# A change to a kernel

A Trainium2 kernel in Tile. Each change is traced through the code before it is run; then its result is given, and at the end why.

## The inputs

From the reference program:

~~~python
D_MODEL = 1024
BATCH = 1
SEQ = 256
DEPTH = 2
NORM_EPS = 1e-6
GLA_HEADS = 4
GLA_DV = D_MODEL // 8
GLA_DK = GLA_DV // 2
GLA_LOWRANK = 16
GLA_TAU = 16.0
GLA_CHUNK = 64
NSA_HEADS = 8
NSA_KV_GROUPS = 2
NSA_HEAD_DIM = D_MODEL // 16
CMP_BLOCK = 32
CMP_STRIDE = 16
CMP_HIDDEN = 4 * NSA_HEAD_DIM
SEL_BLOCK = 64
N_SELECT = 8
WINDOW = 512
Q_BLOCK = 128
D_INNER = 2 * D_MODEL
SSM_HEAD_DIM = 64
SSM_HEADS = D_INNER // SSM_HEAD_DIM
SSM_GROUPS = 4
SSM_STATE = 128
CONV_K = 4
SSM_CHUNK = 64
CONV_CH = D_INNER + 2 * SSM_GROUPS * SSM_STATE
FFN_DENSE = ((8 * D_MODEL // 3 + 127) // 128) * 128
N_EXPERTS = 8
TOP_K = 2
FFN_EXPERT = 7 * D_MODEL // 2
N_EVEN = (DEPTH + 1) // 2
N_ODD = DEPTH // 2
HYB_SPLITS = (GLA_HEADS * GLA_DK, GLA_HEADS * GLA_DK, GLA_HEADS * GLA_DV, GLA_LOWRANK, GLA_HEADS * GLA_DV,
              NSA_HEADS * NSA_HEAD_DIM, 6 * NSA_KV_GROUPS * NSA_HEAD_DIM, 3 * NSA_HEADS)
HYB_IN = sum(HYB_SPLITS)
SSM_SPLITS = (D_INNER, CONV_CH, SSM_HEADS)
def setup_inputs(seed=0):
    out = dict(first_inputs(seed))
    for name, value in second_inputs(seed + 1).items():
        if name != "x":
            out[name + "_2"] = value
    return out
def setup_inputs(seed=0):
    import zlib
    import numpy as np
    out = dict(_drawn_inputs(seed))
    spreads = {}
    factors = {'gla_gk_bias': 5.784,
     'gla_out_norm': 2.71,
     'nsa_cmp_pe': 5.432,
     'dense_mod_b': 3.024,
     'ssm_conv_b': 5.208,
     'ssm_d': 3.36,
     'moe_mod_b': 2.785,
     'norm1_g_2': 3.643,
     'ev_conv_b_2': 8.0,
     'ev_ln_g_2': 7.684,
     'ev_ln_b_2': 8.0,
     'ev_lq1_2': 6.696,
     'ev_lk1_2': 8.0,
     'ev_lq2_2': 8.0,
     'ev_lk2_2': 8.0,
     'ev_subln_g_2': 6.443,
     'od_hy_short_b_2': 8.0,
     'od_hy_b1_2': 8.0,
     'od_hy_freq1_2': 8.0,
     'od_hy_b2_2': 8.0,
     'od_hy_freq2_2': 8.0,
     'od_dn_alog_f_2': 8.0,
     'od_dn_dtb_f_2': 6.907,
     'od_dn_dtb_b_2': 3.666,
     'od_dn_norm_g_2': 8.0}
    for name, (base, spread) in spreads.items():
        noise = np.random.default_rng([zlib.crc32(name.encode()), seed]).standard_normal(out[name].shape)
        drawn = base * np.exp(spread * noise) if base else spread * noise
        out[name] = jnp.asarray(drawn.astype(out[name].dtype))
    for name, factor in factors.items():
        out[name] = (out[name] * factor).astype(out[name].dtype)
    return out
~~~

## The kernel

This version passes the check below. Parts that the changes do not touch are left out, as marked.

~~~python
import math
from contextlib import ExitStack, contextmanager
import numpy as np
import concourse.bass as bass
import concourse.tile as tile
from concourse import mybir
F32 = mybir.dt.float32
F32R = mybir.dt.float32r
I32 = mybir.dt.int32
AF = mybir.ActivationFunctionType
OP = mybir.AluOpType
AX = mybir.AxisListType.X
# ... lines 13 to 108 left out
def nsa_consts():
# ... lines 110 to 121 left out
    c.add("blk", (r == np.arange(4)[None, :]))
# ... lines 123 to 165 left out
def delta_consts():
# ... lines 167 to 170 left out
    while b < 128:
        blk = ((s // b) % 2 == 0) & ((t // b) == (s // b) + 1)
        c.add(f"off{b}", blk)
        c.add(f"oft{b}", blk.T)
# ... lines 175 to 178 left out
    I = {k: np.asarray(v) for k, v in I.items()}
    A = {}
# ... lines 181 to 282 left out
TAPJ = (30, 30, 30, 0)
TAPA, TAPB = (4, 8, 12, 16), (15, 15, 15, 15)
XTRA = {"hyb": (1, 0, 0), "ssm": (2, 0, 0), "ev": (0, 0, 0)}
class K:
    def __init__(self, tc, A, at, ctx):
        self.tc, self.nc, self.A, self.at = tc, tc.nc, A, at
        nc = self.nc
        pool = lambda name, bufs, **kw: ctx.enter_context(tc.tile_pool(reuse_waits="tile", name=name, bufs=bufs, **kw))
        self.cst = pool("cst", 1)
# ... lines 292 to 302 left out
        self.cols_t = self.cst.tile([128, A["cols"].shape[1]], F32, name="cols_t")
        nc.sync.dma_start(self.cols_t, A["cols"])
        self.kb = self.cst.tile([128, A["k_base"].shape[1]], F32, name="kb")
        nc.sync.dma_start(self.kb, A["k_base"])
        rw = A["rows"]
        self.rows_t = self.cst.tile([128, rw.shape[1]], F32, name="rows_t")
        nc.gpsimd.dma_start(self.rows_t, bass.AP(tensor=rw.tensor, offset=rw.offset, ap=[[0, 128], [1, rw.shape[1]]]))
        self.ones = self.cst.tile([128, 128], F32, name="ones")
        nc.vector.memset(self.ones, 1.0)
        self.mhalf = self.cst.tile([128, 8], F32, name="mhalf")
# ... lines 313 to 364 left out
    def split(self, src, hi, lo, eng="act"):
        if eng == "act":
            self.nc.scalar.activation(hi, src, AF.Copy)
        else:
            self.nc.vector.tensor_copy(hi, src)
        self.nc.vector.tensor_tensor(lo, src, hi, op=OP.subtract)
# ... lines 371 to 426 left out
    def ws_streams(self, hs, ws, ps, apart):
        n = len(hs)
        order = list(range(n))[::-1]
        for group in ([[i] for i in order] if apart else [order]):
            for w, p in zip(ws, ps):
                hi, lo = (a.rearrange("p (k n) -> p k n", n=128) for a in w)
                mm = self.nc.tensor.matmul
                for k in range(8):
                    for i in group:
                        st = k == 0 and i == n - 1
                        mm(p[:, i], hi[:, k], hs[i][0][:, k], start=st, stop=False, skip_group_check=True)
                        mm(p[:, i], hi[:, k], hs[i][1][:, k], start=False, stop=False, skip_group_check=True)
                    for i in group:
                        mm(p[:, i], lo[:, k], hs[i][0][:, k], start=False, stop=k == 7, skip_group_check=True)
# ... lines 441 to 485 left out
    def ws_mm(self, p, wh, wl, h, l, start, stop):
        mm = self.nc.tensor.matmul
        mm(p, wh, h, start=start, stop=False, skip_group_check=True)
        mm(p, wh, l, start=False, stop=False, skip_group_check=True)
        mm(p, wl, h, start=False, stop=stop, skip_group_check=True)
# ... lines 491 to 506 left out
    def rstd(self, src, n, pool=None, eps=EPS, name="rstd"):
        nc = self.nc
        m = src.shape[-1]
        v = self.sm.tile([128, m], F32, name=name + "v")
        nc.vector.tensor_scalar(v, src, 1.0 / n, eps, op0=OP.mult, op1=OP.add)
# ... lines 512 to 514 left out
    def square_sums(self, x, ps=None):
        nc = self.nc
        pss = (ps or self.ps)("pss", (128, 2, 128))
        for k in range(8):
            for tt in range(2):
                c = slice(tt * 128, tt * 128 + 128)
                nc.tensor.matmul(pss[:, tt], x[:, k, c], x[:, k, c], start=k == 0 and tt == 0, stop=k == 7,
                                 skip_group_check=True)
# ... lines 523 to 528 left out
    def col_sums(self, p, sq, start=True, stop=True):
        sq = sq.rearrange("p i t -> p (i t)")
        n = p.shape[-1]
        for i in range(n):
            self.nc.tensor.matmul(p[:, i:i + 1], sq[:, i * 128:(i + 1) * 128], self.ones[:, 0:1],
                                  start=start and i == 0, stop=stop, skip_group_check=True)
# ... lines 535 to 563 left out
        nc.vector.tensor_tensor(ga, g, self.mod(key, "A"), op=OP.mult)
# ... lines 565 to 608 left out
        nc = self.nc
        t = self.hp.tile([128, 2, 1024], F32, name="xt", tag="big", bufs=2)
        (eng or nc.sync).dma_start(t, ap.rearrange("(t p) d -> p t d", p=128))
        for k2 in range(4):
            p = self.ps("ptr", (128, 2, 256))
            for j in range(2):
                for tt in range(2):
                    k = k2 * 2 + j
                    nc.tensor.transpose(p[:, j, tt * 128:(tt + 1) * 128], t[:, tt, k * 128:(k + 1) * 128], self.ident)
            nc.vector.tensor_copy(x[:, 2 * k2:2 * k2 + 2], p)
    def early_norm(self, ap, key, n):
        nc = self.nc
        r = self.raw(ap.rearrange("(t p) d -> p t d", p=128))
        hi, lo = (self.cp.tile([128, 8, 256], F32R, name=t, tag=t) for t in ("h_hi", "h_lo"))
        ss = self.sm.tile([128, 2], F32, name="sse")
        junk = self.hp.tile([128, 1024], F32, name="sqe", tag="macc0", bufs=1)
        for tt in range(2):
            nc.scalar.activation(junk, r[:, tt], AF.Square, accum_out=ss[:, tt:tt + 1])
        rs = self.rstd(ss, 1024, name="rse")
        for tt in range(2):
            nc.scalar.activation(r[:, tt], r[:, tt], AF.Copy, scale=rs[:, tt:tt + 1])
        A_, S_ = self.mod(key, "A", n), self.mod(key, "S", n)
        for k2 in range(4):
            p = self.ps("ptr", (128, 2, 256))
            t = self.hp.tile([128, 2, 256], F32, name="h_t", tag="h_t", bufs=2)
            for j in range(2):
                k = k2 * 2 + j
                for tt in range(2):
                    nc.tensor.transpose(p[:, j, tt * 128:(tt + 1) * 128], r[:, tt, k * 128:(k + 1) * 128], self.ident)
                nc.scalar.activation(t[:, j], p[:, j], AF.Identity, scale=A_[:, k:k + 1], bias=S_[:, k:k + 1])
            self.split(t, hi[:, 2 * k2:2 * k2 + 2], lo[:, 2 * k2:2 * k2 + 2])
        self.early = hi, lo
        yield
    def to_tok(self, x, evict, ps=None):
        nc = self.nc
        for tt in range(2):
            for n in range(2):
                p = (ps or self.ps)("ptr")
                for j in range(4):
                    nc.tensor.transpose(p[:, j * 128:(j + 1) * 128], x[:, n * 4 + j, tt * 128:(tt + 1) * 128], self.ident)
                evict(tt, n, p)
    def silu_cols(self, src, name):
        nc = self.nc
        t = self.cst.tile([128, 8], F32, name=name)
        nc.scalar.activation(t, src, AF.Tanh, scale=0.5)
        nc.vector.scalar_tensor_tensor(t, t, 1.0, src, op0=OP.add, op1=OP.mult)
        nc.vector.tensor_scalar(t, t, 0.5, None, op0=OP.mult)
        return t
    def silu_row(self, i, pool, **kw):
        nc = self.nc
        r = pool.tile([128, 1024], F32, name="srow", bufs=1, **kw)
        c = self.A["conds"]
        nc.gpsimd.dma_start(r, bass.AP(tensor=c.tensor, offset=c[i:i + 1].offset, ap=[[0, 128], [1, 1024]]))
        t = self.hp.tile([128, 1024], F32, name="macc0", bufs=1)
        nc.scalar.activation(t, r, AF.Tanh, scale=0.5)
        nc.vector.scalar_tensor_tensor(r, t, 1.0, r, op0=OP.add, op1=OP.mult)
        nc.scalar.activation(r, r, AF.Copy, scale=0.5)
        return r
    def ada(self, key, ap, bias, norm, rows, base, names, parts="SAg"):
        nc = self.nc
        for what in parts:
            m = "SAg".index(what)
            ts = [self.cst.tile([128, 8], F32, name=f"mod_{key}{what}{n}") for n in names]
            for c4 in range(4):
                r = self.ada_raw(ap[(base + m) * 4 + c4]).rearrange("p (j d) -> p j d", j=2)
                for j in range(2):
                    f = c4 * 2 + j
                    for t, s in zip(ts, rows):
                        junk = self.hp.tile([128, 1024], F32, name="macc0", bufs=1)
                        nc.vector.scalar_tensor_tensor(junk, r[:, j], 1.0, s, op0=OP.mult, op1=OP.mult,
                                                       accum_out=t[:, f:f + 1])
                if c4 < 3:
                    yield
            for t, n in zip(ts, names):
                b = bias[:, m * 8:m * 8 + 8]
                if what == "A":
                    nc.vector.scalar_tensor_tensor(t, t, 1.0, b, op0=OP.add, op1=OP.add)
                    nc.vector.tensor_tensor(t, t, norm, op=OP.mult)
                else:
                    nc.vector.tensor_tensor(t, t, b, op=OP.add)
# ... lines 689 to 695 stand in the diff
        return t
    def ada_pe(self, key, ap, bias, norm, blk, base, names, parts="SAg", ps=None):
        nc = self.nc
        for what in parts:
            m = "SAg".index(what)
            p = (ps or self.ps)("pada")
# ... lines 702 to 711 stand in the diff
            row = self.hp.tile([128, 512], F32, name="adar", tag="macc0", bufs=1)
            nc.scalar.activation(row, p, AF.Copy)
            pt = (ps or self.ps)("padt", (128, 4, 128))
            for j in range(4):
                nc.tensor.transpose(pt[:, j], row[:, j * 128:(j + 1) * 128], self.ident)
# ... lines 717 to 729 stand in the diff
        self.debt += self.rate if n is None else n
        while self.debt >= 1:
            self.debt -= 1
            while self.later and next(self.later[0], 1) is not None:
                self.later.pop(0)
    def settle(self):
        while self.mid:
            self.tick(1)
    def queue(self, gen):
        self.later.append(gen)
    def mod(self, key, what, n="l"):
        while (key, n, what) not in self.mods:
            self.tick(1)
        return self.mods[key, n, what]
    def out_proj(self, kts, ap, x, key, ahead=0, accs=None):
        nk = ap.shape[0] * 2
        accs = accs or [self.acc("oacc", (128, 2, 256)) for _ in range(4)]
        made = []
        for c in range(ap.shape[0]):
            while len(made) < min(nk, c * 2 + 2 + ahead):
                made.append(kts(len(made)))
            for j, (hi, lo) in enumerate(self.weights(ap[c])):
                kh, kl = made[c * 2 + j]
                for f in range(8):
                    m = slice(f * 128, f * 128 + 128)
                    self.ws_mm(accs[f // 2][:, f % 2], hi[:, m], lo[:, m], kh, kl,
                               c + j + f % 2 == 0, c * 2 + j == nk - 1)
            self.tick()
        for f in range(8):
            self.resid(x, f, accs[f // 2][:, f % 2], key)
    def resid(self, x, f, y, key):
        g = self.mod(key[0], "g", *key[1:])
        self.nc.vector.scalar_tensor_tensor(x[:, f], y, g[:, f:f + 1], x[:, f], op0=OP.mult, op1=OP.add)
    def load(self, pool, name, key, eng=None):
        a = self.A[key]
        t = pool.tile(list(a.shape), F32, name=name)
        (eng or self.nc.gpsimd).dma_start(t, a)
        return t
    def kload(self, pool, key, eng=None):
        t = self.load(pool, key, key, eng)
        def get(n):
            o, w = self.at[key][n]
            return t[:, o:o + w]
        return get
def swiglu_ffn(S, key, gu, down, x, gate):
    nc = S.nc
    with S.tc.tile_pool(reuse_waits="tile", name="ffn", bufs=5) as wp, S.extra(raw=2, hi=2, lo=2), \
            S.tc.tile_pool(reuse_waits="tile", name="ffng", bufs=1) as gp:
        g = S.raw_mod(x, key, gp, gp)
        h, hid = [], {}
        def hidden(f):
            a = wp.tile([128, 256], F32, name="act")
            if f < 2:
                t = gp.tile([128, 2, 256], F32, name="raw2", bufs=2)
                b = S.raw_pair(g, gu[f], t)
                nc.scalar.activation(a, t[:, 0], AF.Silu, bias=b[:, 0:1])
                nc.vector.scalar_tensor_tensor(a, t[:, 1], b[:, 1:2], a, op0=OP.add, op1=OP.mult)
            else:
                p = S.ps("pgu", (128, 2, 256))
                S.ws_pair(h[0], gu[f], p)
                nc.scalar.activation(a, p[:, 0], AF.Silu)
                nc.vector.tensor_tensor(a, a, p[:, 1], op=OP.mult)
            if f == 0:
                h.append(S.norm_mod(x, key, rb=g[2]))
            ah = wp.tile([128, 256], F32R, name="act_h")
            al = wp.tile([128, 256], F32R, name="act_l")
            S.split(a, ah, al)
            return ah, al
        S.out_proj(hidden, down, x, gate, 2)
def relu2_ffn(S, h, w1, w2, x, gate, key=None):
    nc = S.nc
    with S.tc.tile_pool(reuse_waits="tile", name="mlp", bufs=3) as wp, S.extra(raw=2, hi=2, lo=2):
        g = S.raw_mod(x, key, S.cp, wp) if h is None else None
        h, hid = [h] if h else [], {}
        def hidden(f):
            if f not in hid:
                a = wp.tile([128, 2, 256], F32, name="act2")
                if g and f < 4:
                    b = S.raw_pair(g, w1[f // 2], a)
                    for j in range(2):
# ... lines 810 to 824 left out
def relu2_ffn2(S, hs, w1, w2, xs, keys, then):
    mm = S.nc.tensor.matmul
    nc = S.nc
    with S.tc.tile_pool(reuse_waits="tile", name="mlp2", bufs=3) as wp, S.tc.tile_pool(reuse_waits="tile", name="mlph", bufs=8) as hpool, \
            S.extra(raw=3):
        for q in range(4):
# ... lines 831 to 846 left out
            for n in range(2):
                ps = [two("oacc", (128, 2, 256)) for _ in range(4)]
                one, two = two, one
                last = q == 3 and n == 1
# ... lines 851 to 854 left out
                for part in ([slice(1, 2), slice(0, 1)] if last else [slice(0, 2)]):
# ... lines 856 to 863 left out
                    for i in range(part.stop - 1, part.start - 1, -1):
                        for f in range(4):
                            S.resid(xs[i], n * 4 + f, ps[f][:, i], keys[i])
                        if last:
                            then(i)
def hybrid(S, h, x, gate):
    nc, tc, A = S.nc, S.tc, S.A
    mm = nc.tensor.matmul
    with ExitStack() as st:
        mp = st.enter_context(tc.tile_pool(reuse_waits="tile", name="hyb", bufs=1))
        wk = st.enter_context(tc.tile_pool(reuse_waits="tile", name="hybw", bufs=2))
# ... lines 875 to 903 left out
        blk = stkb[:, 1024:2048].rearrange("p (j o m) -> p j o m", j=2, o=16)
        nc.gpsimd.memset(blk[:, :, :, 30:32], 0.0)
# ... lines 906 to 909 left out
        for j in range(2):
            for g in range(2):
                src = bass.AP(tensor=stkb.tensor, offset=stk[:, j, g].offset, ap=[list(stk[:, j, g].ap[0]), [2, 16], [16, 15]])
                nc.vector.tensor_tensor(blk[:, j, :, g * 15:g * 15 + 15], src, pe[:, j * 16:(j + 1) * 16, None].to_broadcast([128, 16, 15]),
# ... lines 914 to 943 left out
        def to_o(out_r, b, w, p):
# ... lines 945 to 948 left out
            mm(oT[r // 2][b, r % 2, c], w, p, start=key not in begun, stop=True, skip_group_check=True)
            begun.add(key)
        def values(bi, qt, sc):
            vo = 128 * bi
            for ks in range(qt + 1):
                both = []
                for g in range(2):
                    pt = S.ps("ptp", (128, 4, 128))
                    for r in range(4):
                        nc.tensor.transpose(pt[:, r], sc[:, g * 4 + r, ks * 128:(ks + 1) * 128], S.ident)
                    pts = wk.tile([128, 4, 128], F32, name="pts", bufs=3)
                    nc.scalar.activation(pts, pt, AF.Copy)
# ... lines 961 to 969 left out
        for o2 in range(2):
            w1t = [S.raw(A["cmp_w1"][j, :, o2 * 2048:(o2 + 1) * 2048], nc.gpsimd).rearrange("p (a b) -> p a b", b=256) for j in range(2)]
            for o in range(8):
                for j in range(2):
                    mm(pc[j * 32:j * 32 + 32], blk[:, j, o2 * 8 + o], w1t[j][:, o], start=o2 + o == 0, stop=o2 + o == 8,
                       skip_group_check=True)
# ... lines 976 to 1009 left out
        for hh in range(2):
            nc.tensor.transpose(ph[:, hh], z[:, hh * 128:(hh + 1) * 128], S.ident[0:64, 0:64])
# ... lines 1012 to 1016 left out
        for g in range(2):
            for hh in range(2):
                mm(pkc[g * 64:(g + 1) * 64, :15], w2j[:, 0, hh], hc[:, hh, g * 15:(g + 1) * 15], start=hh == 0, stop=hh == 1)
# ... lines 1020 to 1022 left out
        for hh in range(2):
            for g in range(2):
                nc.vector.tensor_copy(rep[:, hh, g, :, :15], hc[:, hh, None, 32 + g * 15:47 + g * 15].to_broadcast([128, 4, 15]))
        vcp = []
        for g in range(2):
            pv = S.ps("pvc", (128, 64))
            for hh in range(2):
                mm(pv, rep[:, hh, g].rearrange("p a b -> p (a b)"), w2j[:, 1, hh], start=hh == 0, stop=hh == 1)
            vb = mp.tile([128, 4, 64], F32, name=f"vb{g}")
            for r in range(4):
                nc.vector.tensor_scalar(vb[:, r], pv, kn("blk")[:, r:r + 1], None, op0=OP.mult)
# ... lines 1034 to 1082 left out
        for tt in range(2):
            s = slice(tt * 128, tt * 128 + 128)
            for hh in range(4):
                b = slice((hh % 2) * 64, (hh % 2) * 64 + 64)
                mm(pa[hh % 2][:, tt, hh // 2], kd[b, hh // 2, s], qd[b, hh // 2, s], start=True, stop=True)
# ... lines 1088 to 1108 left out
        pt = S.ps("ptc", (128, 2, 2, 128))
        for g in range(2):
            for qt in range(2):
                nc.tensor.transpose(pt[:, g, qt], scc[:, qt, 4 * g:4 * g + 4].rearrange("p a b -> p (a b)"), S.ident)
        nc.scalar.activation(pct, pt, AF.Copy)
# ... lines 1114 to 1119 left out
        for tt in range(2):
            po = S.acc("po", (128, 4, 128))
            for hh in range(4):
                mm(po[:, hh], att[:, tt, hh % 2, hh // 2], v[:, tt, hh * 128:(hh + 1) * 128], start=hh == 0, stop=False, skip_group_check=True)
            for q in range(2):
# ... lines 1125 to 1127 left out
                for j in range(2):
                    mm(po[q * 64:(q + 1) * 64, 2 * j:2 * j + 2], qd[:, j, tt * 128 + q * 64:tt * 128 + q * 64 + 64],
                       St[n][:, j], start=False, stop=True, skip_group_check=True)
# ... lines 1131 to 1135 left out
            for hh in range(4):
                nc.vector.scalar_tensor_tensor(oa[:, tt, hh * 128:(hh + 1) * 128], po[:, hh], rd[:, hh:hh + 1],
                                               rs[:, tt, hh * 128:(hh + 1) * 128], op0=OP.mult, op1=OP.mult)
# ... lines 1139 to 1148 left out
def to_mix(S, src, hi, lo, k0, nk, scale):
    nc = S.nc
    for k2 in range(nk // 2):
        p = S.ps("ptm", (128, 2, 256))
        for j in range(2):
            for tt in range(2):
                k = k2 * 2 + j
                nc.tensor.transpose(p[:, j, tt * 128:(tt + 1) * 128], src[tt][:, k * 128:(k + 1) * 128], S.ident)
# ... lines 1157 to 1160 left out
def mamba(S, key, x, gate):
    nc, tc, A = S.nc, S.tc, S.A
    mm = nc.tensor.matmul
    with ExitStack() as st:
        mp = st.enter_context(tc.tile_pool(reuse_waits="tile", name="ssm", bufs=1))
        wk = st.enter_context(tc.tile_pool(reuse_waits="tile", name="ssmw", bufs=2))
        st.enter_context(S.extra(*XTRA["ssm"]))
        g = S.raw_mod(x, key, S.cp, mp)
        cw = mp.tile([128, 24, 4], F32, name="cw")
        nc.vector.tensor_scalar(cw.rearrange("p a b -> p (a b)"), S.c("ssm_conv_w"), 0.5, None, op0=OP.mult)
# ... lines 1171 to 1177 left out
        def conv(f, p, shift=None):
# ... lines 1179 to 1186 left out
            for j in range(2):
                ct = (f + j + 16) if f < 8 else (f + j - 8)
                nc.scalar.activation(u[:, j], xp[:, j, 0:256], AF.Identity, scale=cw[:, ct, 0:1], bias=cb[:, ct:ct + 1])
                for i in range(1, 4):
                    nc.vector.scalar_tensor_tensor(u[:, j], xp[:, j, i:i + 256], cw[:, ct, i:i + 1], u[:, j],
# ... lines 1192 to 1202 left out
        def finish(f, u):
            if f >= 8:
# ... lines 1205 to 1209 left out
                hh = c0 // 64
                for tt in range(2):
                    src = px[:, tt].rearrange("p j (h d) -> p (j h) d", d=64)
                    dst = lambda t: t[tt][:, c0:c0 + 256].rearrange("p (h d) -> p h d", d=64)
                    nc.vector.tensor_tensor(dst(xdt), src, dt[:, tt, hh:hh + 4, None].to_broadcast([128, 4, 64]), op=OP.mult)
                    nc.vector.tensor_tensor(dst(y), src, S.r("ssm_d")[:, hh:hh + 4, None].to_broadcast([128, 4, 64]), op=OP.mult)
# ... lines 1216 to 1230 left out
        def group(g):
# ... lines 1232 to 1239 left out
            for tt in range(2):
                py = S.ps("py")
                for q in range(2):
# ... lines 1243 to 1251 left out
                    for j in range(4):
                        i = q * 4 + j
                        mm(py[:, i * 64:(i + 1) * 64], L[:, j], xdt[tt][:, g * 512 + i * 64:g * 512 + i * 64 + 64],
                           start=i == 0, stop=i == 7, skip_group_check=True)
# ... lines 1256 to 1294 left out
        pt = S.ps("pdtt", (128, 2, 32))
        for tt in range(2):
            nc.tensor.transpose(pt[:, tt], dT[:, tt * 128:(tt + 1) * 128], S.ident[0:32, 0:32])
        dt = mp.tile([128, 2, 32], F32, name="dt")
        nc.vector.tensor_tensor(dt, pt, S.r("dt_bias")[:, None, :].to_broadcast([128, 2, 32]), op=OP.add)
# ... lines 1300 to 1340 left out
def moe_router(S, key):
    nc = S.nc
    R = S.c("router").rearrange("p (k e) -> p k e", e=8)
    AR = S.cst.tile([128, 8, 8], F32, name="AR")
    nc.vector.tensor_tensor(AR, R, S.mod(key, "A")[:, :, None].to_broadcast([128, 8, 8]), op=OP.mult)
# ... lines 1346 to 1349 left out
    SR = S.cst.tile([128, 8], F32, name="SR")
    nc.vector.tensor_copy(SR, p)
    return AR, SR
def moe(S, x, key, router):
    AR, SR = router
    mod = {w: S.mod(key, w) for w in "AS"}
    nc, tc, A = S.nc, S.tc, S.A
    mm = nc.tensor.matmul
    with ExitStack() as st:
        mp = st.enter_context(tc.tile_pool(reuse_waits="tile", name="moe", bufs=1))
        wk = st.enter_context(tc.tile_pool(reuse_waits="tile", name="moew", bufs=2))
# ... lines 1361 to 1395 left out
        def to_tokens(src, xh, xl):
# ... lines 1397 to 1400 left out
            S.to_tok(src, ev_tok, S.acc)
# ... lines 1402 to 1449 left out
        def gathered(xh, xl, es, n, base, name, dst):
# ... lines 1451 to 1471 left out
            pt = S.ps("poh", (128, 2, 256))
            for j in range(2):
                for tt in range(2):
                    nc.tensor.transpose(pt[:, j, tt * 128:(tt + 1) * 128], ohf[:, tt, j * 128:(j + 1) * 128], S.ident)
            ohT = wk.tile([128, 2, 256], F32R, name=name, tag="ohT", bufs=3)
            nc.scalar.activation(ohT, pt, AF.Copy)
# ... lines 1478 to 1526 left out
        def up_small(es, jn, g):
            pg = [S.ps("pg"), S.ps("pu")]
            for gu in range(2):
                for kh in range(2):
                    ws = [S.raw(gu_ap(e, (jn * 2 + gu) * 2 + kh)).rearrange("p (k n) -> p k n", n=512) for e in es]
                    for k in range(4):
                        i = kh * 4 + k
                        for h, w in enumerate(ws):
                            q = slice(h * 64, h * 64 + 64)
                            mm(pg[gu][q], g[2][:, i, q], w[:, k], start=i == 0, stop=i == 7, skip_group_check=True)
# ... lines 1537 to 1542 left out
        def turned(a):
            pt = S.ps("pat", (128, 4, 128))
            for j in range(4):
                nc.tensor.transpose(pt[:, j], a[:, j * 128:(j + 1) * 128], S.ident)
            return pt
        def down_large(e, jn, a, py, weights):
            pt = turned(a)
            ah = wk.tile([128, 4, 128], F32R, name="eah", bufs=2)
            al = wk.tile([128, 4, 128], F32R, name="eal", bufs=2)
            S.split(pt, ah, al)
# ... lines 1553 to 1558 left out
        def down_small(es, jn, a, py):
            pt = turned(a)
            at = wk.tile([128, 4, 128], F32, name="eat", tag="eah", bufs=2)
            nc.scalar.activation(at, pt, AF.Copy)
            for c in range(2):
                ws = [S.raw(down_ap(e, jn * 2 + c)).rearrange("p (k n) -> p k n", n=1024) for e in es]
                for j in range(2):
                    k = c * 2 + j
                    for n in range(2):
                        for h, w in enumerate(ws):
                            q = slice(h * 64, h * 64 + 64)
                            mm(py[n][q], at[:, k, q], w[:, j, n * 512:n * 512 + 512], start=jn + k == 0,
                               stop=jn * 4 + k == 27, skip_group_check=True)
# ... lines 1572 to 1601 left out
                down_large(e, jn, a, pyl, S.weights)
            else:
                down_small((4 + 2 * e, 5 + 2 * e), jn, a, pys)
            if jn == 6:
                combine(G_[kind, e], pyl if kind == "l" else pys, S.ps)
        pend = None
        for n, u in enumerate(units):
            a = first_half(*u)
            if n == 0:
                G_["s", 0], G_["s", 1] = quad()
                G_["l", 2], G_["l", 3] = pair(xh, xl, 1, 0)
            if pend:
                second_half(*pend)
            pend = (*u, a)
        second_half(*pend)
        def spare_weights(ap):
            r = xr.tile([128, 2048], F32, name="wraw")
            nc.sync.dma_start(r, ap)
            out = []
            for o in (0, 1024):
                p = xr.tile([128, 2, 1024], F32R, name="wpair", tag="wraw")
                S.split(r[:, o:o + 1024], p[:, 0], p[:, 1])
                out.append((p[:, 0], p[:, 1]))
            return out
        nmax = nc.values_load(mxi[0:1, 0:1], min_val=0, max_val=320)
        with tc.If(nmax > 128):
            x0 = xr.tile([128, 8, 256], F32, name="x0", tag="wraw")
            nc.sync.dma_start(x0.rearrange("p k t -> p (k t)"), keep)
            vh = S.hp.tile([128, 2, 1024], F32R, name="vh", tag="h_hi")
            vl = S.hp.tile([128, 2, 1024], F32R, name="vl", tag="h_lo")
            to_tokens(x0, vh, vl)
            for e in range(8):
                if e % 2 == 0:
                    two = pair(vh, vl, e // 2, 128 if e < 4 else 64)
                g = two[e % 2]
                for jn in range(7):
                    down_large(e, jn, act(up_large(e, jn, g, spare_weights)), pyl, spare_weights)
                combine(g, pyl, S.ps)
def even_lambda(S):
    nc = S.nc
    t = S.hp.tile([128, 2, 64], F32, name="lamt", tag="h_t", bufs=2)
    lq = S.rows_t[:, S.at["rows"]["lq1"][0]:S.at["rows"]["lq1"][0] + 128]
    lk = S.rows_t[:, S.at["rows"]["lk1"][0]:S.at["rows"]["lk1"][0] + 128]
    nc.vector.tensor_tensor(t.rearrange("p a b -> p (a b)"), lq, lk, op=OP.mult)
    s = S.cst.tile([128, 2], F32, name="lams")
    nc.vector.tensor_reduce(s, t, axis=AX, op=OP.add)
    nc.scalar.activation(s, s, AF.Exp)
    lam = S.cst.tile([128, 1], F32, name="lam")
    nc.vector.tensor_tensor(lam, s[:, 1:2], s[:, 0:1], op=OP.subtract)
    nc.vector.tensor_scalar(lam, lam, -0.2, None, op0=OP.add)
    return lam
def even_mixer(S, hs, xs, gates, neglam, then):
    nc, tc, A = S.nc, S.tc, S.A
    mm = nc.tensor.matmul
    with ExitStack() as st:
        mp = st.enter_context(tc.tile_pool(reuse_waits="tile", name="ev", bufs=1))
        wk = st.enter_context(tc.tile_pool(reuse_waits="tile", name="evw", bufs=2))
        st.enter_context(S.extra(*XTRA["ev"]))
        kr = S.kload(mp, "k_rope")
        cw = mp.tile([128, 4, 31], F32, name="ecw")
        nc.vector.tensor_scalar(cw.rearrange("p a b -> p (a b)"), S.c("ev_conv_w"), 0.5, None, op0=OP.mult)
        lng = mp.tile([128, 8], F32, name="lng")
        nc.vector.tensor_scalar(lng[:, 0:4], S.c("ev_ln_g"), 0.5, None, op0=OP.mult)
        nc.vector.tensor_scalar(lng[:, 4:8], S.c("ev_ln_b"), 0.5, None, op0=OP.mult)
        subg = mp.tile([128, 1], F32, name="subg")
        nc.vector.tensor_scalar(subg, S.c("subln"), 0.8, None, op0=OP.mult)
        cu = S.hp.tile([128, 4, 2, 256], F32, name="cu", tag="big", bufs=2)
        q = mp.tile([128, 4, 2, 256], F32, name="q")
        k = mp.tile([128, 4, 2, 256], F32, name="k")
        v = mp.tile([128, 2, 2, 512], F32, name="v")
        th_of = {}
        def ev_conv(f, p):
            j = f // 2
            if f % 2 == 0:
                th = wk.tile([128, 2, 256], F32, name="uth", tag="rp")
                nc.scalar.activation(th, p, AF.Tanh, scale=0.5)
                th_of[j] = th
                return
            u = wk.tile([128, 2, 288], F32, name="up", bufs=4)
            nc.gpsimd.memset(u, 0.0)
# ... lines 1682 to 1690 stand in the diff
                for c, u, w in taps[:n]:
                    nc.vector.scalar_tensor_tensor(c, u, w, c, op0=OP.mult, op1=OP.add)
            del taps[:n]
        def ev_qk(f, p):
            dst = q[:, f] if f < 4 else k[:, f - 4]
            t = wk.tile([128, 256], F32, name="rt")
            nc.scalar.activation(t, p[:, 0], AF.Copy)
            nc.scalar.activation(dst[:, 1], p[:, 1], AF.Copy)
            p2 = S.ps("prope", (128, 256))
            mm(p2, kr("swap"), t, start=True, stop=True)
            nc.vector.tensor_tensor(t, t, kr("cos"), op=OP.mult)
            nc.vector.tensor_tensor(dst[:, 0], p2, kr("sin"), op=OP.mult)
            nc.vector.tensor_tensor(dst[:, 0], dst[:, 0], t, op=OP.add)
        S.proj_ws2(hs, A["ev_ws"][0:2], ev_conv, 0, 2)
        S.proj_ws2(hs, A["ev_ws"][2:4], ev_conv, 4)
        S.proj_ws2(hs, A["ev_ws"][4:8], ev_qk)
        S.proj_tok2(hs, A["ev_v"], lambda i, tt, p: nc.scalar.activation(v[:, i, tt], p, AF.Copy))
        mix = [[pl.tile([128, 8, 256], F32R, name="mix", tag=t) for t in ("h_hi", "h_lo")] for pl in (S.hp, S.cp)]
        at = [EV_MIX.index(i) for i in range(8)]
        def conv_norm():
            pm = S.ps("pmu", (128, 2, 256))
            for j in range(4):
                mm(pm, S.ones, cu[:, j], start=j == 0, stop=j == 3)
            mu = wk.tile([128, 2, 256], F32, name="mu", tag="rp")
            nc.vector.tensor_scalar(mu, pm, 1.0 / 512, None, op0=OP.mult)
            pv = S.ps("pvar", (128, 4))
            for j in range(4):
                nc.vector.tensor_tensor(cu[:, j], cu[:, j], mu, op=OP.subtract)
                sq = wk.tile([128, 2, 256], F32, name="lsq", tag="mixt")
                nc.scalar.activation(sq, cu[:, j], AF.Square)
                S.col_sums(pv, sq, j == 0, j == 3)
            rw = S.inv_rows(pv, 512).rearrange("p (i t) -> p i t", i=2)
            for j in range(4):
                c = cu[:, j]
                nc.vector.tensor_tensor(c, c, rw, op=OP.mult)
                nc.vector.tensor_scalar(c, c, lng[:, j:j + 1], lng[:, 4 + j:5 + j], op0=OP.mult, op1=OP.add)
                th = wk.tile([128, 2, 256], F32, name="lth", tag="rp")
                t = wk.tile([128, 2, 256], F32, name="mixt", tag="mixt")
                nc.scalar.activation(th, c, AF.Tanh)
                nc.vector.scalar_tensor_tensor(t, th, 1.0, c, op0=OP.add, op1=OP.mult)
                for i in range(2):
                    S.split(t[:, i], mix[i][0][:, at[j]], mix[i][1][:, at[j]])
        def weights_of(hh):
            PTs = []
            for i in range(2):
                keys = (0, 1) if i == 0 else (1,)
                nk = 256 * len(keys)
                PT = wk.tile([128, nk // 128, 256], F32, name="PT", tag=f"PT{i}")
                for qt in range(2):
                    es, rs = [], []
                    two = [S.ps("psc", (128, nk)) for _ in range(2)]
                    for a, ks in enumerate(keys):
                        for m, p in enumerate(two):
                            b = slice(m * 64, m * 64 + 64)
                            mm(p[:, a * 256:(a + 1) * 256], q[b, hh, i, qt * 128:(qt + 1) * 128], k[b, hh, ks], start=True, stop=True)
                    for m, p in enumerate(two):
                        mx = S.sm.tile([128, 1], F32, name=f"emx{m}")
                        nc.vector.tensor_reduce(mx, p, axis=AX, op=OP.max)
                        nc.vector.tensor_scalar(mx, mx, -0.125, None, op0=OP.mult)
                        e = wk.tile([128, nk], F32, name=f"e{m}", tag=f"e{m}")
                        su = S.sm.tile([128, 1], F32, name=f"esu{m}")
                        nc.scalar.activation(e, p, AF.Exp, scale=0.125, bias=mx, accum_out=su)
                        nc.vector.reciprocal(su, su)
                        es.append(e)
                        rs.append(su)
                    nc.vector.tensor_tensor(rs[1], rs[1], neglam, op=OP.mult)
                    nc.vector.tensor_scalar(es[1], es[1], rs[1], None, op0=OP.mult)
                    last.append(nc.vector.scalar_tensor_tensor(es[0], es[0], rs[0], es[1], op0=OP.mult, op1=OP.add))
                    pt = S.acc("ppt", (128, nk // 128, 128))
                    for kt in range(nk // 128):
                        nc.tensor.transpose(pt[:, kt], es[0][:, kt * 128:(kt + 1) * 128], S.ident)
                    nc.scalar.activation(PT[:, :, qt * 128:(qt + 1) * 128], pt, AF.Copy)
                PTs.append(PT)
            return PTs
        def values_of(hh, PTs):
            po = S.acc("poT", (128, 2, 256))
            for i in range(2):
                keys = (0, 1) if i == 0 else (1,)
                n = 2 * len(keys)
                for kt in range(n):
                    mm(po[:, i], v[:, keys[kt // 2], kt % 2, hh * 128:(hh + 1) * 128], PTs[i][:, kt], start=kt == 0, stop=kt == n - 1)
            sq = wk.tile([128, 2, 256], F32, name="osq", tag="rp")
            nc.scalar.activation(sq, po, AF.Square)
            pn = S.acc("pn", (128, 4))
            S.col_sums(pn, sq)
            t = wk.tile([128, 2, 256], F32, name="mixt", tag="mixt")
            nc.scalar.activation(t, po, AF.Copy, scale=subg)
            rw = S.inv_rows(pn, 128, ps=S.acc).rearrange("p (i t) -> p i t", i=2)
            nc.vector.tensor_tensor(t, t, rw, op=OP.mult)
            for i in range(2):
                S.split(t[:, i], mix[i][0][:, at[4 + hh]], mix[i][1][:, at[4 + hh]])
        late, last = [], []
# ... lines 1783 to 1790 stand in the diff
        values_of(*late.pop(0))
        S.out_proj2(mix, A["ev_out"], xs, gates, then)
def hyena_spectra(S):
    nc, tc, A = S.nc, S.tc, S.A
    mm = nc.tensor.matmul
    Hd = [S.dp.tile([128, 5, 512], F32, name=f"Hspec{o}") for o in range(2)]
    with ExitStack() as st:
        wk = st.enter_context(tc.tile_pool(reuse_waits="tile", name="hyf", bufs=1))
        kh = S.kload(wk, "k_hy1", nc.sync)
        w1 = S.load(wk, "hw1", "hy_w1", nc.sync)
        w2 = S.load(wk, "hw2", "hy_w2", nc.sync)
        w3 = S.load(wk, "hw3", "hy_w3", nc.sync)
        yield
        khy = S.kload(wk, "k_hy", nc.sync)
        skip = S.load(wk, "hskip", "hy_skip", nc.sync)
        hf = S.c("hyf")
        yield
        def layer(lhsT, rhs, j):
            p = S.acc("phy", (128, 256))
            mm(p[:64], lhsT, rhs, start=True, stop=True)
            arg = wk.tile([64, 256], F32, name="harg")
            nc.vector.tensor_scalar(arg, p[:64], hf[0:64, j:j + 1], hf[0:64, j + 1:j + 2], op0=OP.add, op1=OP.mult)
            n = wk.tile([64, 256], F32, name="hn")
            nc.vector.tensor_scalar(n, arg, 1.0 / (2 * math.pi), 12582912.0, op0=OP.mult, op1=OP.add)
            nc.vector.tensor_scalar(n, n, -12582912.0, None, op0=OP.add)
            c1, c2 = 6.28125, 2 * math.pi - 6.28125
            nc.vector.scalar_tensor_tensor(arg, n, -c1, arg, op0=OP.mult, op1=OP.add)
            nc.vector.scalar_tensor_tensor(arg, n, -c2, arg, op0=OP.mult, op1=OP.add)
            nc.vector.tensor_scalar(arg, arg, 3.1415925, -3.1415925, op0=OP.min, op1=OP.max)
            o = wk.tile([64, 256], F32, name=f"hid{j}")
            nc.scalar.activation(o, arg, AF.Sin)
            return o
        hid = layer(w1, kh("z")[0:33], 0)
        hid = layer(w2, hid, 2)
        fls, invs = [], []
        for o in range(2):
            fl = wk.tile([128, 2, 2, 512], F32, name="fl", bufs=2)
            pn = S.acc("phn")
            for tt in range(2):
                for d in range(2):
                    p = S.acc("pfl")
                    c = (o * 2 + d) * 512
                    mm(p, hid[:, tt * 128:(tt + 1) * 128], w3[:, c:c + 512], start=True, stop=True)
                    nc.vector.tensor_tensor(fl[:, d, tt], p, kh("decay")[:, tt * 512:(tt + 1) * 512], op=OP.mult)
                    ab = wk.tile([128, 512], F32, name="fab", bufs=2)
                    nc.scalar.activation(ab, fl[:, d, tt], AF.Abs)
                    mm(pn, S.ones, ab, start=tt + d == 0, stop=tt + d == 2)
            inv = wk.tile([128, 512], F32, name="finv", bufs=2)
            nc.vector.reciprocal(inv, pn)
            fls.append(fl)
            invs.append(inv)
        for o in range(2):
            fl, inv = fls[o], invs[o]
            for tt in range(2):
                g1 = wk.tile([128, 512], F32, name="g1")
                nc.vector.scalar_tensor_tensor(g1, fl[:, 1, tt], khy("not0")[:, tt:tt + 1], fl[:, 0, tt], op0=OP.mult, op1=OP.add)
                nc.vector.tensor_tensor(fl[:, 1, tt], fl[:, 0, tt], fl[:, 1, tt], op=OP.subtract)
                nc.vector.tensor_tensor(fl[:, 0, tt], g1, inv, op=OP.mult)
                nc.vector.tensor_tensor(fl[:, 1, tt], fl[:, 1, tt], inv, op=OP.mult)
            nc.vector.tensor_tensor(fl[0:1, 0, 0], fl[0:1, 0, 0], skip[:, o * 512:(o + 1) * 512], op=OP.add)
        for o in range(2):
            fl = fls[o]
            for i in range(5):
                p = S.acc("pH")
                for tt in range(2):
                    if i < 2:
                        l = khy("fre")[:, tt * 256 + i * 128:tt * 256 + i * 128 + 128]
                    elif i < 4:
                        l = kh("him")[:, tt * 256 + (i - 2) * 128:tt * 256 + (i - 2) * 128 + 128]
                    else:
                        l = kh("hre2")[:, tt * 128:(tt + 1) * 128]
                    mm(p, l, fl[:, 1 if 2 <= i < 4 else 0, tt], start=tt == 0, stop=tt == 1)
                H = wk.tile([128, 512], F32, name="Hev", bufs=2)
                nc.scalar.activation(H, p, AF.Copy)
                nc.gpsimd.dma_start(Hd[o][:, i], H)
    yield Hd
def hyena(S, h, Hd, yo):
    nc, tc, A = S.nc, S.tc, S.A
    mm = nc.tensor.matmul
    with ExitStack() as st:
        mp = st.enter_context(tc.tile_pool(reuse_waits="tile", name="hy", bufs=1))
        wk = st.enter_context(tc.tile_pool(reuse_waits="tile", name="hyw", bufs=2))
# ... lines 1873 to 1929 left out
def odd_mixer(S, hs, Hd, x, gate):
    nc, tc, A = S.nc, S.tc, S.A
    mm = nc.tensor.matmul
    with ExitStack() as st:
# ... lines 1934 to 1944 left out
        with tc.tile_pool(reuse_waits="tile", name="odf", bufs=2) as wk:
            cw = wk.tile([128, 12, 5], F32, name="dcw", bufs=1)
            nc.vector.tensor_scalar(cw.rearrange("p a b -> p (a b)"), S.c("dn_w"), 0.5, None, op0=OP.mult)
            def conv(f, p):
# ... lines 1949 to 1953 left out
                nc.scalar.activation(u, xp[:, :, 0:256], AF.Copy, scale=cw[:, f, 0:1])
                for i in range(1, 5):
                    nc.vector.scalar_tensor_tensor(u, xp[:, :, i:i + 256], cw[:, f, i:i + 1], u, op0=OP.mult, op1=OP.add)
# ... lines 1957 to 1993 left out
            pt = S.ps("prt", (128, 2, 2, 16))
            for i in range(2):
                for tt in range(2):
                    nc.tensor.transpose(pt[:, i, tt], rT[:, i * 256 + tt * 128:i * 256 + tt * 128 + 128], S.ident[0:16, 0:16])
            f3 = lambda t: t.rearrange("p i t e -> p (i t) e")
            pt3, g3 = f3(pt), f3(g)
# ... lines 2000 to 2026 left out
    nc, tc, A = S.nc, S.tc, S.A
# ... lines 2028 to 2030 left out
        wk = st.enter_context(tc.tile_pool(reuse_waits="tile", name="dnw", bufs=2))
# ... lines 2032 to 2209 left out
def build(tc, A, at, out):
    nc = tc.nc
    tm = lambda ap: ap.rearrange("(t p) d -> p t d", p=128)
    with ExitStack() as st:
# ... lines 2214 to 2217 left out
        x = S.cst.tile([128, 8, 256], F32, name="x")
# ... lines 2219 to 2222 left out
        blk = S.cond_block([sc, sl, scc])
# ... lines 2224 to 2229 left out
        def ada2p(i, j, names="lc", parts="SAg"):
            return S.ada_pe(f"{i}{j}", A[f"ada{i}"], S.c(f"ada_b{i}", j * 24, 24), S.c(f"norm{j + 1}_{i}"),
                            blk, j * 3, [(n, " lc".index(n)) for n in names], parts)
        rb = S.rms(x)
        next(spectra)
        with S.extra(raw=3, side="right"):
            first = [S.ada_pe("hyb", A["hyb_mod"], S.c("hyb_mod_b"), None, blk, 0, [("l", 0)], "S"), S.ada_pe("hyb", A["hyb_mod"], S.c("hyb_mod_b"), S.c("hyb_norm"), blk, 0, [("l", 0)], "A")]
# ... lines 2237 to 2241 left out
        S.queue(S.ada_pe("dense", A["dense_mod"], S.c("dense_mod_b"), S.c("dense_norm"), blk, 0, [("l", 0)], "AS"))
# ... lines 2243 to 2300 left out
    feeds, A = {}, {}
# ... lines 2302 to 2304 left out
        A[n] = nc.dram_tensor(f"in_{n}_dram", a.shape, mybir.dt.from_np(a.dtype), kind="ExternalInput").ap()
# ... lines 2306 to 2310 left out
~~~

## The check

Each version is built for the chip and then run in the instruction-level simulator with its race detector on. The run must end, and the outputs must be finite and agree with the reference within bounds. A version can fail by a data race, a semaphore race, a deadlock, NaN or inf, wrong values, a read of memory that it has not written, or a refusal by the build. The simulator fills memory that was never written with NaN and refuses most reads of bytes that still belong to an earlier tile. Tile gives a tile its slot at its first write; tiles of one tag take their slots in the order in which the code first writes them, while other ready work may be reordered; a deadlock over slots is found when the kernel is built. The race detector takes semaphore waits and drains, with what follows from them, as order. Queue order serves between TensorE's matmuls and transposes, except in the row-tile case below; on another engine it does not order a compute instruction's write after an earlier compute instruction's read, whatever the distance. It also counts as data races, when nothing orders them, two engines on one PSUM bank and 32-partition quadrant, reads included; two matmuls from different row tiles of one tiling mode into one bank and quadrant; and two Pool instructions in which different Q7 cores both read or both write the same 16 partitions, the cores being counted from each operand's start partition. A wait on an engine's compute instruction covers its earlier compute instructions. Most reads of SBUF or PSUM bytes last written under another tensor's name are refused, padding included.

## Change 1, to the kernel above

~~~diff
--- before.py
+++ after.py
@@ -689,7 +689,7 @@
                 self.mods[key, n, what] = t
             yield
     def cond_block(self, conds):
-        t = self.cst.tile([128, 8, 64], F32, name="cblk")
+        t = self.cst.tile([128, 8, 32], F32, name="cblk")
         self.nc.gpsimd.memset(t, 0.0)
         for i, s in enumerate(conds):
             self.nc.vector.tensor_copy(t[:, :, i], s)
@@ -702,10 +702,10 @@
             for c4 in range(4):
                 r = self.ada_raw(ap[(base + m) * 4 + c4]).rearrange("p (k n) -> p k n", n=1024)
                 for k in range(2):
-                    g = c4 * 2 + k
                     for h in range(2):
-                        nc.tensor.matmul(p[h * 64:h * 64 + 64], blk[:, g], r[:, k, h * 512:(h + 1) * 512],
-                                         start=g == 0, stop=g == 7, skip_group_check=True)
+                        q = (k * 2 + h) * 32
+                        nc.tensor.matmul(p[q:q + 32], blk[:, c4 * 2 + k], r[:, k, h * 512:(h + 1) * 512],
+                                         start=c4 == 0, stop=c4 == 3, skip_group_check=True)
                 self.mid = c4 < 3
                 if self.mid:
                     yield
@@ -717,13 +717,12 @@
             for n, i in names:
                 t = self.cst.tile([128, 8], F32, name=f"mod_{key}{what}{n}")
                 t3 = t.rearrange("p (h j) -> p h j", h=2)
-                src = pt.rearrange("p j (h q) -> p h j q", h=2)[:, :, :, i]
+                src = pt.rearrange("p j (k h q) -> p k h j q", k=2, h=2)[:, :, :, :, i]
                 b3 = bias[:, m * 8:m * 8 + 8].rearrange("p (h j) -> p h j", h=2)
+                nc.vector.scalar_tensor_tensor(t3, src[:, 0], 1.0 if what == "A" else 0.0, b3, op0=OP.add, op1=OP.add)
+                nc.vector.tensor_tensor(t3, src[:, 1], t3, op=OP.add)
                 if what == "A":
-                    nc.vector.scalar_tensor_tensor(t3, src, 1.0, b3, op0=OP.add, op1=OP.add)
                     nc.vector.tensor_tensor(t, t, norm, op=OP.mult)
-                else:
-                    nc.vector.tensor_tensor(t3, src, b3, op=OP.add)
                 self.mods[key, n, what] = t
             yield
     def tick(self, n=None):
@@ -1682,9 +1681,13 @@
             nc.vector.scalar_tensor_tensor(u[:, :, 15:271], th_of[j], 1.0, p, op0=OP.add, op1=OP.mult)
             c = cu[:, j]
             nc.scalar.activation(c, u[:, :, 0:256], AF.Identity, scale=cw[:, j, 0:1], bias=S.c("ev_conv_b", j, 1))
+            if j == 3:
+                for i in range(1, 31):
+                    nc.gpsimd.scalar_tensor_tensor(c, u[:, :, i:i + 256], cw[:, j, i:i + 1], c, op0=OP.mult, op1=OP.add)
+                return
             for i in range(1, 31):
                 taps.append((c, u[:, :, i:i + 256], cw[:, j, i:i + 1]))
-            conv_taps(TAPJ[j])
+            conv_taps(30)
         taps = []
         def conv_taps(n):
             with tc.high_priority(offset=-600):
@@ -1783,8 +1786,6 @@
         for hh in range(4):
             late.append((hh, weights_of(hh)))
             S.tick(3)
-            with tc.issue_after(last[TAPA[hh] - 1].ins):
-                conv_taps(TAPB[hh])
             if hh:
                 values_of(*late.pop(0))
         conv_norm()
~~~

### Trace

1. The diff, hunk by hunk.
- `cond_block`: tile `cblk` goes from [128, 8, 64] to [128, 8, 32] F32, 2048 to 1024 bytes per partition, in the `cst` pool.
- `ada_pe` matmuls: two 64-partition outputs of `p` become four 32-partition outputs at `q = (k * 2 + h) * 32`. `start` and `stop` now go by `c4`.
- `ada_pe` eviction: the view of `pt` has a new axis k, and the two k halves are added on VectorE.
- `ev_conv`: for j == 3, thirty `nc.gpsimd.scalar_tensor_tensor` run in place on `cu[:, 3]`. For the other j, `conv_taps(30)` replaces `conv_taps(TAPJ[j])`.
- Main head loop: the `issue_after` block with `conv_taps(TAPB[hh])` is removed.

2. Is 32 columns enough in `cblk`? `cond_block([sc, sl, scc])` writes columns 0, 1 and 2. The readers use i = 0 for hyb and dense, and `" lc".index(n)` gives 1 or 2. The memset covers all 32 columns, so columns 3..31 are zero and written. Only `ada_pe` is printed as a reader, through `blk[:, c4 * 2 + k]`, a [128, 32] stationary operand. Other callers, if any, stand in omitted lines.

3. Matmul destinations by hand. At c4 = 0: (k,h) = (0,0) gives q = 0, (0,1) gives 32, (1,0) gives 64, (1,1) gives 96. The outputs are [32, 512] F32, exactly one bank wide. The stationary operand has 128 rows and 32 columns, and the moving operand is [128, 512]. The output widths match the stationary columns. Is start partition 96 legal? The Trainium skill's tensor engine page lists column positions 0/32/64/96 for the output's start partition, so the fourth strip is legal.

4. Does one strip's `start` destroy another's sums? The Trainium skill's PSUM page says that a first matmul clears the written bits of its bank only on the 32-partition quadrants it writes. Each strip is one quadrant. Trip c4 = 0 issues one starting matmul per quadrant; c4 = 1, 2 add with start False; c4 = 3 stops. Four matmuls per quadrant, eight per h across both k, which is the old count. The printed `pc[j*32:j*32+32]` group in `hybrid` opens two strips in the same manner.

5. Can two of these be counted as a row-tile collision? All four use K = 128 from partition 0, so they share one row tile and differ only in column tile, with disjoint quadrants. TensorE queue order serves. ScalarE reads `p` by `activation(row, p, AF.Copy)` after the last trip; that is a tracked dependency on the same tile.

6. Is every byte that `row` copies written? The four strips cover partitions 0..127 and all 512 columns. The unused condition columns give sums of products with zero. The transposes therefore read finite data.

7. The eviction. `pt[d, j, part]` with part = k*64 + h*32 + i. The rearrange `(k h q)` with k=2, h=2 gives q = 32, matching. After index i, `src` is (p, k, h, j); `src[:, 0]` is (p, h, j) with steps 32 and 128. Feature h*512 + j*128 + d belongs in column h*4 + j, and `t3` as (p, h, j) puts it there. For i = 1, h = 1, j = 3, k = 1: part 97, column 7. That is right.

8. The arithmetic. For "A": k0 + 1 + bias, then + k1, then times norm. For "S" or "g": k0 + 0.0 + bias, then + k1. The old result was the full sum with the same terms; only rounding order changes. `norm` None occurs only with "S". Each VectorE instruction takes one PSUM input (`src[:, 0]` or `src[:, 1]`); `b3` and `t3` are SBUF, so the one-PSUM-input rule holds. The in-place `t3` has the same pattern for input and output, and the read of it after the previous write gets its wait from Tile.

9. `ev_conv`, j = 0, 1, 2. `TAPJ` was 30 for each, so `conv_taps(30)` does the same: 30 appended, 30 drained, list empty.

10. j = 3. Formerly 30 taps were left and removed in the head loop: 15 at hh = 0, 15 at hh = 1, nothing at 2 and 3. Now the 30 are issued on Pool and `return` precedes the append. Are all taps applied once? i = 0 is the ScalarE activation with bias; i = 1..30 are the Pool loop. The widest slice is 30:286 of 288, inside `u`. Columns 0..14 and 271..287 were zeroed by `nc.gpsimd.memset(u, 0.0)`, the middle written by VectorE. Nothing unwritten is read.

11. Order around the Pool chain. Each instruction reads and writes `c` and reads `u` and `cw`; Tile follows these as ordinary tile accesses. All operands start at partition 0, so core k always has the same 16 partitions; no cross-core sharing arises. The first reader afterwards is `conv_norm`: `mm(pm, S.ones, cu[:, j])`, then VectorE subtract in place. Both access `cu[:, 3]` and get waits on Pool's last write. `u` has `bufs=4` and four j, so no slot is reused in this function.

12. Is the Pool instruction itself legal? No operand is in PSUM: `c` is in `big`, `u` and `cw` are SBUF, the scalar is [128, 1] F32. The patterns are [128, 2, 256]. The Trainium skill names elementwise `tensor_tensor`, `memset` and copies on GpSimd, and does not say whether scalar_tensor_tensor builds there. No other printed line issues it on Pool. This stays the open risk: a refusal by the build would be its form.

13. Removed block. `issue_after` gave only a scheduling edge behind `last[...]`; the data waits come from tile accesses. `last` is still defined and appended to, and `TAPJ`, `TAPA`, `TAPB` merely go unused. Could longer Pool work block a slot cycle? The Pool chain waits on ScalarE's activation and VectorE's `u` only, both earlier. Pool DMAs such as `Hd[o][:, i]` from `hyena_spectra` are traced far before the chain, so it is unlikely to delay them.

14. Space shrinks by 1024 bytes per partition in `cst`; no tag grows.

15. Weighing. No race, unwritten read or wrong index follows from the printed lines. The riskiest new access is the in-place Pool chain on `cu[:, 3]`, closed by `mm(pm, S.ones, cu[:, j], ...)` depending on the same tile; the four PSUM strips close on the per-quadrant clear. What remains is whether the build accepts the Pool form of the instruction. The forecast is a pass, with refusal by the build as the main alternative.

Verdict before the run: it passes the check (chance of passing: 72 in 100).

### Result

The version was refused by the build.

~~~text
ValueError: I-21707: Engine Pool is invalid for TensorScalarPtr instruction. Must be DVE. A scalar_tensor_tensor runs only on the Vector engine (DVE), and the compiler refuses the program. Use nc.vector.scalar_tensor_tensor
  line 2274, in build: even_mixer(S, [h, S.early], [x, cx], [("00",), ("00", "c")], neglam, norm("01"))
  line 1708, in even_mixer: S.proj_ws2(hs, A["ev_ws"][2:4], ev_conv, 4)
  line 423, in proj_ws2: evict(f, p)
  line 1686, in ev_conv: nc.gpsimd.scalar_tensor_tensor(c, u[:, :, i:i + 256], cw[:, j, i:i + 1], c, op0=OP.mult, op1=OP.add)
~~~

## Trying a fix

Step 12 left this open. I-21707 names the `nc.gpsimd.scalar_tensor_tensor` at line 1686: TensorScalarPtr on Pool, "Must be DVE". The repair needs Pool instructions computing tap times `u` plus `c`: two `tensor_tensor`, with the weight broadcast. No other printed line issues this form on Pool.

~~~diff
--- before.py
+++ after.py
@@ -1683,6 +1683,8 @@
             nc.scalar.activation(c, u[:, :, 0:256], AF.Identity, scale=cw[:, j, 0:1], bias=S.c("ev_conv_b", j, 1))
             if j == 3:
+                t = wk.tile([128, 2, 256], F32, name="tapm", tag="mixt")
                 for i in range(1, 31):
-                    nc.gpsimd.scalar_tensor_tensor(c, u[:, :, i:i + 256], cw[:, j, i:i + 1], c, op0=OP.mult, op1=OP.add)
+                    nc.gpsimd.tensor_tensor(t, u[:, :, i:i + 256], cw[:, j, i:i + 1, None].to_broadcast([128, 2, 256]), op=OP.mult)
+                    nc.gpsimd.tensor_tensor(c, c, t, op=OP.add)
                 return
             for i in range(1, 31):
~~~

Both instructions are plain `tensor_tensor` on SBUF, so the scalar operand that made the refused form is gone. The product tile borrows a slot of tag `mixt`, whose printed tiles have the same 2048 bytes, so space does not grow. It is written before each read, and its slot frees after the last add. All operands start at partition 0. What remains is the build's view of the zero-step broadcast on Pool, and later checks not yet reached. A pass is likely. Chance of passing: 82 in 100.

The patched version passed the check.

The run confirms that Pool takes two `tensor_tensor` per tap, one with a broadcast weight; the patched version was not run on a chip. The patch cures the fault and keeps the taps on Pool. The forecast blamed "the scalar operand that made the refused form"; the message names the instruction and the operation, and gives no operand as the reason. Given up: one instruction per tap, and a later `mixt` tile may wait for the chain.

## Why change 1 failed

The deciding rule is the builder's, and the message states it: this operation belongs to the Vector engine alone. Shapes, memory and data play no part. Before the change the same arithmetic stood in `conv_taps` as `nc.vector.scalar_tensor_tensor(c, u, w, c, op0=OP.mult, op1=OP.add)`, and being on `nc.vector` is what protected it. The second projection's f = 7 gives j = 3.

On a chip. The build refuses this version, so no program exists and nothing reaches a chip.

The trace in hindsight. Step 12 asked the right question, whether `nc.gpsimd.scalar_tensor_tensor` is legal, checked memory and patterns, and left the point open. Step 15 then named the dependency from `mm(pm, S.ones, cu[:, j], ...)` as what closes the riskiest access. That line orders the data and says nothing about engine legality. Step 15 kept refusal by the build as the main alternative, yet forecast a pass at 72 in 100 on the point left open.

The printed code gave a sign, not a proof: every other printed `scalar_tensor_tensor` is on `nc.vector`, while the Pool work printed in the kernel is `memset` and `dma_start`. Knowing the builder's rule would have settled the case before the run.

Step 13's "only" was wrong, though nothing turned on it: the chain also reads `cw`, which VectorE writes earlier and step 11 names. Step 13 also set the Pool DMAs aside without tracing a slot or queue. The patched version, with its chain at the same place, built without a slot deadlock and passed.

To carry over. When a change moves an instruction from `nc.vector` to `nc.gpsimd`, check that this exact operation is accepted on Pool before tracing its data; by this message `scalar_tensor_tensor` is not, while the repair's two `tensor_tensor` passed.
